# A change to a kernel

A Trainium2 kernel in raw Bass. Each change is traced through the code before it is run; then its result is given, and at the end why.

## The inputs

From the reference program:

~~~python
D_MODEL = 1024
BATCH = 1
SEQ = 256
DEPTH = 2
CHUNK = 64
MIX_DIM = D_MODEL
MLA_HEADS = 8
MLA_NOPE = 64
MLA_ROPE = 32
MLA_V = 64
Q_LORA = 384
KV_LORA = 256
Q_BLOCK = 128
ROPE_THETA = 10000.0
CA_HEADS = 8
CA_HEAD_DIM = 64
LEFT_CHUNKS = 8
REL_CLIP = 128
FFN_DIM = 3584
N_EXPERTS = 8
TOP_K = 2
EXPERT_BLOCK = 256
EPS = 1e-6
NEG_INF = -1e30
CA_DIM = CA_HEADS * CA_HEAD_DIM
IN_SPLITS = (Q_LORA, KV_LORA, MLA_ROPE, CA_DIM, CA_DIM, CA_DIM)
IN_DIM = sum(IN_SPLITS)
N_DENSE = (DEPTH + 1) // 2
N_MOE = DEPTH // 2
kernel_name = 'hybrid_mla_chunkattn_moe_encoder'
_drawn_inputs = setup_inputs
def setup_inputs(seed: int = 0) -> dict:
    key = jax.random.key(seed)
    ks = jax.random.split(key, 20)
    nrm = lambda k, shape, fan: jax.random.normal(k, shape, jnp.float32) * (fan ** -0.5)
    gain = lambda k, shape: 1.0 + 0.02 * jax.random.normal(k, shape, jnp.float32)
    return {
        'x': jax.random.normal(ks[0], (BATCH, SEQ, D_MODEL), jnp.float32),
        'attn_norm': gain(ks[1], (DEPTH, D_MODEL)),
        'w_in': nrm(ks[2], (DEPTH, D_MODEL, IN_DIM), D_MODEL),
        'q_norm': gain(ks[3], (DEPTH, Q_LORA)),
        'w_uq': nrm(ks[4], (DEPTH, Q_LORA, MLA_HEADS * (MLA_NOPE + MLA_ROPE)), Q_LORA),
        'kv_norm': gain(ks[5], (DEPTH, KV_LORA)),
        'w_ukv': nrm(ks[6], (DEPTH, KV_LORA, MLA_HEADS * (MLA_NOPE + MLA_V)), KV_LORA),
        'rel_bias': 0.1 * jax.random.normal(ks[7], (DEPTH, CA_HEADS, 2 * REL_CLIP + 1), jnp.float32),
        'w_out': nrm(ks[8], (DEPTH, MIX_DIM, D_MODEL), MIX_DIM),
        'ffn_norm': gain(ks[9], (DEPTH, D_MODEL)),
        'dense_w1': nrm(ks[10], (N_DENSE, D_MODEL, FFN_DIM), D_MODEL),
        'dense_w3': nrm(ks[11], (N_DENSE, D_MODEL, FFN_DIM), D_MODEL),
        'dense_w2': nrm(ks[12], (N_DENSE, FFN_DIM, D_MODEL), FFN_DIM),
        'w_router': nrm(ks[13], (N_MOE, D_MODEL, N_EXPERTS), D_MODEL),
        'moe_w1': nrm(ks[14], (N_MOE, N_EXPERTS, D_MODEL, FFN_DIM), D_MODEL),
        'moe_w3': nrm(ks[15], (N_MOE, N_EXPERTS, D_MODEL, FFN_DIM), D_MODEL),
        'moe_w2': nrm(ks[16], (N_MOE, N_EXPERTS, FFN_DIM, D_MODEL), FFN_DIM),
        'final_norm': gain(ks[17], (D_MODEL,)),
    }
def setup_inputs(seed=0):
    import zlib
    import numpy as np
    out = dict(_drawn_inputs(seed))
    spreads = {}
    factors = {'attn_norm': 4.894,
     'q_norm': 8.0,
     'kv_norm': 4.668,
     'rel_bias': 2.89,
     'final_norm': 8.228,
     'ffn_norm': 2.887}
    for name, (base, spread) in spreads.items():
        noise = np.random.default_rng([zlib.crc32(name.encode()), seed]).standard_normal(out[name].shape)
        drawn = base * np.exp(spread * noise) if base else spread * noise
        out[name] = __import__('jax').numpy.asarray(drawn.astype(out[name].dtype))
    for name, factor in factors.items():
        out[name] = (out[name] * factor).astype(out[name].dtype)
    return out
~~~

## The kernel

This version passes the check below. Parts that the changes do not touch are left out, as marked.

~~~python
from contextlib import ExitStack
import concourse.bass as bass
import numpy as np
from concourse import mybir
F32 = mybir.dt.float32
F32R = mybir.dt.float32r
I32 = mybir.dt.int32
ALU = mybir.AluOpType
ACT = mybir.ActivationFunctionType
AX = mybir.AxisListType
P = 128
D = 1024
SEQ = 256
TB = SEQ // P
DC = D // P
DEPTH = 2
Q_LORA, KV_LORA, ROPE = 384, 256, 32
LATENT = Q_LORA + KV_LORA
LC = LATENT // P
QC = Q_LORA // P
HEADS, HD, NOPE = 8, 64, 64
QK_MLA = NOPE + ROPE
CA = HEADS * HD
IN_DIM = LATENT + ROPE + 3 * CA
CA_Q, CA_K, CA_V = LATENT + ROPE, LATENT + ROPE + CA, LATENT + ROPE + 2 * CA
HALF = ROPE // 2
CHUNK = 64
REL = 128
FFN = 3584
EXPERTS = 8
EPS = 1e-6
NEG = -1e30
TILE = 2048
N_IN = 4
REST = IN_DIM - N_IN * 512
ATTN_TILES = 2 * N_IN + 1 + 2 + 1 + 4
UNIT = 512
UNITS = FFN // UNIT
UNIT_TILES = 6
FFN_TILES = UNIT_TILES * UNITS
RAW, HI, LO = 6, 3, 3
LEAD = 3
HEAD_STEPS = 2 * HEADS
W_OUT_ORDER = [(0, 1), (0, 0), (1, 0), (1, 1)]
SCORES = P + SEQ
NORMS = 5
PERIOD = 3 * P
PASS_SLOTS = P
C_ID, C_MASK, C_TRI, C_ONE, C_IOTA = 0, P, P + SCORES, 2 * P + SCORES, 3 * P + SCORES
C_COS = C_IOTA + P
C_SIN = C_COS + TB * HALF
C_ALL = C_SIN + TB * HALF
FIRST_TILE = {"attn0": 0, "ffn0": ATTN_TILES, "attn1": ATTN_TILES + FFN_TILES,
              "moe": 2 * ATTN_TILES + FFN_TILES}
def build(nc, t, out):
    with ExitStack() as ctx:
        def sb(name, shape, dt=F32):
            return ctx.enter_context(nc.sbuf_tensor(name, shape, dt))
        def sem(name):
            return ctx.enter_context(nc.semaphore(name))
# ... lines 61 to 64 left out
        xn = sb("xn", [P, TB, D])
        xT_hi = sb("xT_hi", [P, DC, SEQ], F32R)
        xT_lo = sb("xT_lo", [P, DC, SEQ], F32R)
        z = sb("z", [P, TB, IN_DIM])
        uT_hi = sb("uT_hi", [P, LC, SEQ], F32R)
        uT_lo = sb("uT_lo", [P, LC, SEQ], F32R)
# ... lines 71 to 85 left out
        n_ms = sb("n_ms", [P, TB])
        n_sd = sb("n_sd", [P, TB])
        n_inv = sb("n_inv", [P, NORMS, TB])
        l_ss = sb("l_ss", [P, 4])
        l_ms = sb("l_ms", [P, 4])
        l_sd = sb("l_sd", [P, 4])
# ... lines 92 to 97 left out
        chosen = sb("chosen", [P, TB, EXPERTS + 1])
        gates = sb("gates", [P, TB, EXPERTS + 1])
        pos = sb("pos", [P, TB, EXPERTS + 1])
        full = sb("full", [P, 2])
        full_i = sb("full_i", [P, 1], I32)
        ps = ctx.enter_context(nc.psum_tensor("ps", [P, 8, 512], F32))
        ext_dram = nc.dram_tensor("ext_dram", [DEPTH * HEADS, P * PERIOD], F32, kind="Internal").ap()
        ident = const[:, C_ID:C_ID + P]
        mask = const[:, C_MASK:C_MASK + SCORES]
        tri = const[:, C_TRI:C_TRI + P]
        ones = const[:, C_ONE:C_ONE + P]
        iota = const[:, C_IOTA:C_IOTA + P]
# ... lines 110 to 112 left out
        z_flat = z[:, :, :].rearrange("p b n -> p (b n)")
        silu = z_flat[:, 0:2 * UNIT].rearrange("p (b n) -> p b n", b=TB)
        hid = z_flat[:, 2 * UNIT:4 * UNIT].rearrange("p (b n) -> p b n", b=TB)
        junk = z_flat[:, 0:4 * UNIT].rearrange("p (h b n) -> p h b n", h=2, b=TB)
        y_sb = z_flat[:, 4 * UNIT:4 * UNIT + D]
        pick = z_flat[:, 6 * UNIT:6 * UNIT + SEQ].rearrange("p (b s) -> p b s", b=TB)
        pickT = z_flat[:, 6 * UNIT + SEQ:6 * UNIT + 2 * SEQ]
        landed = [sem(f"landed{i}") for i in range(RAW)]
        hi_ready = sem("hi_ready")
        lo_ready = sem("lo_ready")
# ... lines 123 to 136 left out
        norm_inv = sem("norm_inv")
# ... lines 138 to 140 left out
        xn_ready = sem("xn_ready")
# ... lines 142 to 147 left out
        tr_done = sem("tr_done")
        tr_hi = sem("tr_hi")
        tr_lo = sem("tr_lo")
# ... lines 151 to 179 left out
        gate_exp = sem("gate_exp")
        chosen_done = sem("chosen_done")
        pos_done = sem("pos_done")
        routed = sem("routed")
        pos_moved = sem("pos_moved")
        pick_done = sem("pick_done")
        ga_done = sem("ga_done")
        ga_hi = sem("ga_hi")
        ga_lo = sem("ga_lo")
        st_done = sem("st_done")
        st_out = sem("st_out")
        y_out = sem("y_out")
        sct_done = sem("sct_done")
        x_acc = sem("x_acc")
        dve_step = sem("dve_step")
# ... lines 195 to 216 left out
        def round_hi(act, n, step=0):
            act.wait_ge(landed[n % RAW], 16 * (n // RAW + 1) + 16 * (UNIT_TILES // RAW) * step)
            if n >= HI:
                act.wait_ge(used, n - HI + 1 + UNIT_TILES * step)
            w = width(n)
            nc.scalar.activation(w_hi[:, n % HI, 0:w], raw[:, n % RAW, 0:w], ACT.Copy).then_inc(hi_ready, 1)
        def split_lo(dve, n, step=0):
            dve.wait_ge(hi_ready, n + 1 + UNIT_TILES * step)
            if n >= LO:
                dve.wait_ge(used, n - LO + 1 + UNIT_TILES * step)
            w = width(n)
            nc.vector.tensor_tensor(w_lo[:, n % LO, 0:w], raw[:, n % RAW, 0:w],
                                    w_hi[:, n % HI, 0:w].bitcast(F32), ALU.subtract).then_inc(lo_ready, 1)
        def multiplied(eng, n, step=0):
            eng.wait_ge(used, n + 1 + UNIT_TILES * step)
# ... lines 232 to 235 left out
        def bank(b, n=512):
            return ps[:, b, 0:n]
        half_cols = [slice(0, D // 2), slice(D // 2, D)]
        tok = [slice(b * P, (b + 1) * P) for b in range(TB)]
        HEAD_ORDER = [(True, h) for h in range(HEADS)] + [(False, h) for h in range(HEADS)]
        def head_dims(ca):
            return HD if ca else QK_MLA
        EXPERT_STEPS = UNITS
        MOE = FIRST_TILE["moe"]
        DENSE_UNITS = TB * UNITS
        def passes(emit, eng, p):
            it0 = p * EXPERTS
            emit(eng, it0, True, False)
            with eng.Fori(it0 + 1, it0 + EXPERTS - 1) as it:
                emit(eng, it, False, False)
            emit(eng, it0 + EXPERTS - 1, False, True)
# ... lines 252 to 291 left out
                def of(name):
                    return t[name][0, bass.ds(e, 1)].rearrange("e a b -> (e a) b")
# ... lines 294 to 310 left out
        def _(pool):
            def load_gain(k):
                src = [t["attn_norm"][0:1], t["ffn_norm"][0:1], t["attn_norm"][1:2], t["ffn_norm"][1:2], t["final_norm"]][k]
                if k:
                    pool.wait_ge(xg_ready, 4 * k)
                pool.dma_start(gain[:, :], src.to_broadcast([P, D])).then_inc(gain_in, 16)
            def load_lat_gain(layer):
                if layer:
                    pool.wait_ge(lat_ready, 4 * layer)
                pool.dma_start(lat_gain[:, 0:Q_LORA], t["q_norm"][layer:layer + 1].to_broadcast([P, Q_LORA])).then_inc(lat_gain_in, 16)
                pool.dma_start(lat_gain[:, Q_LORA:LATENT], t["kv_norm"][layer:layer + 1].to_broadcast([P, KV_LORA])).then_inc(lat_gain_in, 16)
            def load_bias(layer):
                if layer:
                    pool.wait_ge(sc_out, HEAD_STEPS * layer)
                for first, base, n in ((0, 2 * REL - 1, P), (P, REL - 1, SEQ)):
                    e = ext_dram[layer * HEADS:(layer + 1) * HEADS, base:base + 1]
                    src = bass.AP(e.tensor, e.offset, [[PERIOD - 1, P], [P * PERIOD, HEADS], [1, n]])
                    pool.dma_start(bias[:, :, first:first + n], src).then_inc(bias_in, 16)
                pool.wait_ge(bias_in, 32 * (layer + 1))
                for diagonal in (0, 2 * P):
                    nc.gpsimd.memset(bias[0:CHUNK, :, diagonal + CHUNK:diagonal + P], NEG).then_inc(bias_ready, 1)
            load_gain(0)
            load_lat_gain(0)
            pool.dma_start(ext[:, REL - 1:PERIOD], t["rel_rev"][:, 0:2 * REL + 1]).then_inc(rel_in, 16)
            pool.dma_start(wr[:, :, :], t["w_router"][0].rearrange("(k p) e -> p k e", p=P)).then_inc(router_in, 16)
            pool.wait_ge(rel_in, 16)
            nc.gpsimd.tensor_copy(ext[:, 0:REL - 1], ext[:, REL - 1:REL].to_broadcast([DEPTH * HEADS, REL - 1])).then_inc(ext_done, 1)
            pool.wait_ge(ext_done, 1)
            rows = bass.AP(ext[:, :].tensor, ext[:, :].offset, [ext[:, :].ap[0], [0, P], [1, PERIOD]])
            pool.dma_start(ext_dram.rearrange("h (r d) -> h r d", r=P), rows).then_inc(ext_out, 16)
            pool.wait_ge(ext_out, 16)
            load_bias(0)
            load_gain(1)
            load_gain(2)
            load_lat_gain(1)
            load_bias(1)
            load_gain(3)
            load_gain(4)
        @block.scalar
        def _(act):
            def squares(k, h, acc=0):
                if k == 0:
                    act.wait_ge(x_in[h], 16)
                elif k < NORMS - 1:
                    act.wait_ge(x_updated, 4 * (k - 1) + TB * (h + 1))
                for b in range(TB):
                    if k == NORMS - 1:
                        act.wait_ge(x_acc, acc + TB * h + b + 1)
                    nc.scalar.activation(junk[:, h, b, :], x[:, b, half_cols[h]], ACT.Square,
                                         accum_out=n_ss[:, h, b:b + 1]).then_inc(norm_ss, 1)
            def root(k):
                act.wait_ge(norm_ms, k + 1)
                nc.scalar.activation(n_sd[:, :], n_ms[:, :], ACT.Sqrt).then_inc(norm_sd, 1)
            def transposed_hi(k, h):
                for g in (2 * h, 2 * h + 1):
                    act.wait_ge(tr_done, 4 * k + g + 1)
                    nc.scalar.activation(xT_hi[:, 2 * g:2 * g + 2, :], bank(4 * (k % 2) + g), ACT.Copy).then_inc(tr_hi, 1)
            def attention(layer):
# ... lines 369 to 407 left out
                def kv_copy(g):
                    for b in range(TB):
                        kv = bank(4 + 2 * g + b).rearrange("p (h c) -> p h c", c=2 * HD)
                        nc.scalar.activation(k_mla[:, b, 4 * g:4 * g + 4, 0:NOPE], kv[:, :, 0:HD], ACT.Copy)
                        v = v_mla[:, b, :].rearrange("p (h c) -> p h c", c=HD)
                        nc.scalar.activation(v[:, 4 * g:4 * g + 4, :], kv[:, :, HD:2 * HD], ACT.Copy).then_inc(kv_out, 1)
                multiplied(act, n0 + 2 * N_IN + 3)
                for s in range(HEAD_STEPS + 4):
                    i = HEAD_STEPS * layer + s
                    if s < HEAD_STEPS:
# ... lines 418 to 451 left out
                squares(next_norm, 1)
                transposed_hi(next_norm, 1)
                root(next_norm)
            def ffn(n, step, u0, blocks, extra=None, cut=False, xtra_end=None, k_norm=None, ending=None):
                def silu_of(f, st=None):
                    multiplied(act, n + 1 if st is None else n + 5, step if st is None else st)
                    for b in range(blocks):
                        act.wait_ge(hid_done, u0 + blocks * f + b + 1 - blocks) if not _is_zero(u0, f) else None
                        scale = 1.0 if k_norm is None else n_inv[:, k_norm, b:b + 1]
                        nc.scalar.activation(silu[:, b, :], bank(b), ACT.Silu, scale=scale).then_inc(silu_done, 1)
                def hidden_hi(f):
                    for b in range(blocks):
                        act.wait_ge(ht_done, u0 + blocks * f + b + 1)
                        nc.scalar.activation(uT_hi[:, 0:4, tok[b]],
                                             bank(2 + b).rearrange("p (k s) -> p k s", s=P), ACT.Copy).then_inc(ht_hi, 1)
                round_hi(act, n + 3, step)
                if k_norm is not None:
                    act.wait_ge(norm_inv, k_norm + 1)
                silu_of(0)
                for j in (4, 5, 6):
                    round_hi(act, n + j, step)
                if extra:
                    extra()
                hidden_hi(0)
                def unit(f, st, tail):
                    round_hi(act, n + 7, st)
                    round_hi(act, n + 8, st)
                    silu_of(f, st)
                    for j in (9, 10, 11, 12)[:4 - tail]:
                        round_hi(act, n + j, st)
                    hidden_hi(f)
                with act.Fori(1, UNITS - 1) as f:
                    unit(f, step + f - 1, 0)
                unit(UNITS - 1, step + UNITS - 2, 1 if cut else 0)
                if xtra_end:
                    xtra_end()
                if ending:
                    ending(lambda j: round_hi(act, n + 7 + j, step + UNITS - 1))
                elif not cut:
                    round_hi(act, n + 7, step + UNITS - 1)
                    round_hi(act, n + 8, step + UNITS - 1)
            def gathered_hi(it):
                for g in range(2):
                    act.wait_ge(ga_done, 2 * it + g + 1)
                    nc.scalar.activation(xT_hi[:, 4 * g:4 * g + 4, 0:P], bank(1 + 2 * g).rearrange("p (k s) -> p k s", s=P),
                                         ACT.Copy).then_inc(ga_hi, 1)
            def expert(act, it, first, last):
                def pick_copy():
                    if not first:
                        act.wait_ge(sct_done, 4 * it)
                    act.wait_ge(st_done, it + 1)
                    nc.scalar.activation(pickT, ps[:, 6, 0:SEQ], ACT.Copy).then_inc(st_out, 1)
                def gather_next():
                    if not last:
                        gathered_hi(it + 1)
                ffn(MOE, EXPERT_STEPS * it, DENSE_UNITS + UNITS * it, 1, extra=pick_copy, cut=last, xtra_end=gather_next)
                if last:
                    nc.scalar.activation(n_sd[:, :], n_ms[:, :], ACT.Sqrt)
                act.wait_ge(y_half, it + 2)
                if not first:
                    act.wait_ge(sct_done, 4 * it)
                for g in range(2):
                    if g == 1:
                        multiplied(act, MOE + 5, EXPERT_STEPS * it + UNITS - 1)
                    nc.scalar.activation(y_sb[:, 512 * g:512 * g + 512], bank(4 + g), ACT.Copy).then_inc(y_out, 1)
            def renew(round_next):
                round_next(0)
                squares(2, 0)
                transposed_hi(2, 0)
                round_next(1)
                squares(2, 1)
                transposed_hi(2, 1)
                root(2)
# ... lines 525 to 534 left out
            act.wait_ge(router_in, 16)
            nc.scalar.activation(wr_parts[:, :, 0, :], wr[:, :, :], ACT.Copy).then_inc(rw_hi, 1)
            attention(1)
            act.wait_ge(gate_exp_in, 1)
            nc.scalar.activation(r1[:, 5, :], r1[:, 4, :], ACT.Exp).then_inc(gate_exp, 1)
            gathered_hi(0)
            passes(expert, act, 0)
            act.wait_ge(routed, 1)
            more = act.value_load(full_i[0:1, 0:1], min_val=0, max_val=1)
            with act.If(more == 1):
# ... lines 545 to 558 left out
        def _(dve):
            chain = [0]
            def link(ins):
                chain[0] += 1
                ins.then_inc(dve_step, 1)
                dve.wait_ge(dve_step, chain[0])
# ... lines 565 to 702 left out
            def ffn(n, step, u0, blocks, extra=None, cut=False, xtra_end=None, mid=None, k_norm=None, ending=None):
                def hidden(f, st=None):
                    multiplied(dve, n + 3 if st is None else n + 7, step if st is None else st)
                    for b in range(blocks):
                        dve.wait_ge(silu_done, u0 + blocks * f + b + 1)
                        if not _is_zero(u0, f):
                            dve.wait_ge(ht_done, u0 + blocks * f + b + 1 - blocks)
                        if k_norm is None:
                            ins = nc.vector.tensor_tensor(hid[:, b, :], bank(2 + b), silu[:, b, :], ALU.mult)
                        else:
                            ins = nc.vector.scalar_tensor_tensor(hid[:, b, :], bank(2 + b), n_inv[:, k_norm, b:b + 1],
                                                                 silu[:, b, :], ALU.mult, ALU.mult)
                        ins.then_inc(hid_done, 1)
                def hidden_lo(f):
                    for b in range(blocks):
                        dve.wait_ge(ht_hi, u0 + blocks * f + b + 1)
                        nc.vector.tensor_tensor(uT_lo[:, 0:4, tok[b]], bank(2 + b).rearrange("p (k s) -> p k s", s=P),
                                                uT_hi[:, 0:4, tok[b]].bitcast(F32), ALU.subtract).then_inc(ht_lo, 1)
                for j in (3, 4, 5, 6):
                    split_lo(dve, n + j, step)
                hidden(0)
                if extra:
                    extra()
                hidden_lo(0)
                def unit(f, st, tail):
                    for j in (7, 8, 9, 10):
                        split_lo(dve, n + j, st)
                    hidden(f, st)
                    for j in (11, 12)[:2 - tail]:
                        split_lo(dve, n + j, st)
                    hidden_lo(f)
                with dve.Fori(1, UNITS - 1) as f:
                    unit(f, step + f - 1, 0)
                if mid:
                    mid()
                unit(UNITS - 1, step + UNITS - 2, 1 if cut else 0)
                if xtra_end:
                    xtra_end()
                if ending:
                    ending(lambda j: split_lo(dve, n + 7 + j, step + UNITS - 1))
                elif not cut:
                    split_lo(dve, n + 7, step + UNITS - 1)
                    split_lo(dve, n + 8, step + UNITS - 1)
            def route():
                L, idx, first, left = (rt[:, i] for i in range(4))
                oh1, oh2, tmp = (rt[:, i] for i in range(4, 7))
                io = bass.AP(iota.tensor, iota.offset, [iota.ap[0], [0, TB], [1, EXPERTS]])
                def per_token(i):
                    v = r1[:, i, :]
                    return bass.AP(v.tensor, v.offset, [v.ap[0], v.ap[1], [0, EXPERTS]])
                dve.wait_ge(logit_done, 1)
                for b in range(TB):
                    ins = nc.vector.tensor_scalar(tmp[:, b, :], ps[:, b, EXPERTS:2 * EXPERTS], n_inv[:, 3, b:b + 1], None, ALU.mult)
                link(ins)
                for b in range(TB):
                    ins = nc.vector.scalar_tensor_tensor(L[:, b, :], ps[:, b, 0:EXPERTS], n_inv[:, 3, b:b + 1], tmp[:, b, :],
                                                         ALU.mult, ALU.add)
                link(ins)
                def top(src, value, onehot):
                    link(nc.vector.tensor_reduce(r1[:, value, :], src, AX.X, ALU.max))
                    link(nc.vector.tensor_tensor(tmp, src, per_token(value), ALU.is_equal))
                    link(nc.vector.scalar_tensor_tensor(idx, tmp, -float(EXPERTS), io, ALU.mult, ALU.add))
                    link(nc.vector.tensor_reduce(r1[:, 2, :], idx, AX.X, ALU.min))
                    link(nc.vector.tensor_tensor(onehot, idx, per_token(2), ALU.is_equal))
                top(L, 0, oh1)
                link(nc.vector.tensor_scalar(first, oh1, -1.0, 1.0, ALU.mult, ALU.add))
                link(nc.vector.tensor_tensor(left, L, first, ALU.mult))
                link(nc.vector.scalar_tensor_tensor(left, oh1, -3e38, left, ALU.mult, ALU.add))
                top(left, 1, oh2)
                link(nc.vector.tensor_tensor(chosen[:, :, 0:EXPERTS], oh1, oh2, ALU.add))
                nc.vector.memset(chosen[:, :, EXPERTS:EXPERTS + 1], 0.0).then_inc(chosen_done, 1)
                nc.vector.tensor_tensor(r1[:, 4, :], r1[:, 1, :], r1[:, 0, :], ALU.subtract).then_inc(gate_exp_in, 1)
                dve.wait_ge(gate_exp, 1)
                link(nc.vector.tensor_scalar(r1[:, 6, :], r1[:, 5, :], 1.0, None, ALU.add))
                link(nc.vector.reciprocal(r1[:, 7, :], r1[:, 6, :]))
                link(nc.vector.tensor_tensor(r1[:, 3, :], r1[:, 5, :], r1[:, 7, :], ALU.mult))
                link(nc.vector.tensor_tensor(tmp, oh1, per_token(7), ALU.mult))
                link(nc.vector.tensor_tensor(first, oh2, per_token(3), ALU.mult))
                link(nc.vector.tensor_tensor(gates[:, :, 0:EXPERTS], tmp, first, ALU.add))
                dve.wait_ge(pos_done, 1)
                nc.vector.memset(pos[:, :, EXPERTS:EXPERTS + 1], 0.0)
                cnt = ps[:, 2, 0:3 * EXPERTS]
                nc.vector.tensor_copy(pos[:, :, 0:EXPERTS], cnt[:, 0:TB * EXPERTS].rearrange("p (b e) -> p b e", b=TB))
                link(nc.vector.tensor_reduce(full[:, 0:1], cnt[:, 2 * EXPERTS:3 * EXPERTS], AX.X, ALU.max))
                link(nc.vector.tensor_scalar(full_i[:, :], full[:, 0:1], float(PASS_SLOTS), None, ALU.is_gt))
                nc.vector.memset(full[:, 1:2], 0.0).then_inc(routed, 1)
            def make_pick(it, p, e):
                for b in range(TB):
                    src = iota
                    ins = nc.vector.tensor_scalar(pick[:, b, :], src, pos[:, b, bass.ds(e, 1)],
                                                  chosen[:, b, bass.ds(e, 1)], ALU.is_equal, ALU.mult)
                ins.then_inc(pick_done, 1)
            def gathered_lo(it):
                for g in range(2):
                    dve.wait_ge(ga_hi, 2 * it + g + 1)
                    nc.vector.tensor_tensor(xT_lo[:, 4 * g:4 * g + 4, 0:P], bank(1 + 2 * g).rearrange("p (k s) -> p k s", s=P),
                                            xT_hi[:, 4 * g:4 * g + 4, 0:P].bitcast(F32), ALU.subtract).then_inc(ga_lo, 1)
            def accumulate(it, e):
                for g in range(2):
                    for b in range(TB):
                        dve.wait_ge(sct_done, 4 * it + 2 * g + b + 1)
                        if not (isinstance(it, int) and it == 0):
                            dve.wait_ge(x_acc, 4 * it)
                        cols = slice(512 * g, 512 * g + 512)
                        src = bank(6 + g) if b == 0 else bank(1 + 2 * g)
                        nc.vector.scalar_tensor_tensor(x[:, b, cols], src, gates[:, b, bass.ds(e, 1)], x[:, b, cols],
                                                       ALU.mult, ALU.add).then_inc(x_acc, 1)
            def expert_of(p):
                def expert(dve, it, first, last):
                    e = it - p * EXPERTS
                    def previous():
                        if not first:
                            accumulate(it - 1, e - 1)
                    def pick_next():
                        if not last:
                            dve.wait_ge(st_done, it + 1)
                            make_pick(it + 1, p, e + 1)
                    def gather_next():
                        if not last:
                            gathered_lo(it + 1)
                    ffn(MOE, EXPERT_STEPS * it, DENSE_UNITS + UNITS * it, 1, extra=previous, cut=last,
                        xtra_end=gather_next, mid=pick_next)
                return expert
            def renew(split_next):
                split_next(0)
                dve.wait_ge(y_half, 1)
                add_half(2, 0)
                gain_half(2, 0)
                multiplied(dve, FIRST_TILE["attn1"] - 1)
                add_half(2, 1)
                transposed_lo(2, 0)
                gain_half(2, 1)
                split_next(1)
                transposed_lo(2, 1)
                inverse_rms(2)
# ... lines 838 to 846 left out
            attention(0)
            dve.wait_ge(norm_inv, 2)
            ffn(FIRST_TILE["ffn0"], 0, 0, TB, k_norm=1, ending=renew)
            dve.wait_ge(rw_hi, 1)
            nc.vector.tensor_tensor(wr_parts[:, :, 1, :], wr[:, :, :], wr_parts[:, :, 0, :].bitcast(F32), ALU.subtract).then_inc(rw_lo, 1)
            attention(1)
            dve.wait_ge(norm_inv, 4)
            dve.wait_ge(tr_done, 16)
            for b in range(TB):
                ins = nc.vector.tensor_scalar(xn[:, b, :], xn[:, b, :], n_inv[:, 3, b:b + 1], None, ALU.mult)
            ins.then_inc(xn_ready, 1)
            route()
            dve.wait_ge(routed, 1)
            make_pick(0, 0, 0)
            gathered_lo(0)
            passes(expert_of(0), dve, 0)
            accumulate(EXPERTS - 1, EXPERTS - 1)
            dve.wait_ge(x_acc, 4 * EXPERTS)
            more = dve.value_load(full_i[0:1, 0:1], min_val=0, max_val=1)
            with dve.If(more == 1):
# ... lines 867 to 882 left out
        def _(pe):
            def tile_ready(n, step=0):
                pe.wait_ge(lo_ready, n + 1 + UNIT_TILES * step)
            def transpose_x(k, h):
                pe.wait_ge(xg_ready, 4 * k + TB * (h + 1))
                for g in (2 * h, 2 * h + 1):
                    for c in range(2):
                        for b in range(TB):
                            last = nc.tensor.transpose(ps[:, 4 * (k % 2) + g, c * SEQ + b * P:c * SEQ + (b + 1) * P],
                                                       xn[:, b, (2 * g + c) * P:(2 * g + c + 1) * P], ident)
                    last.then_inc(tr_done, 1)
            def multiply(n, step, cols, acts, k0, outs, first, last, between=None):
                tile_ready(n, step)
                hi, lo = hi_of(n, cols), lo_of(n, cols)
                K = hi.shape[1]
# ... lines 898 to 1013 left out
                    n += 1
                    if (g, half) == (1, 0):
                        transpose_x(k_norm + 1, 0)
            def ffn(n, step, u0, blocks, extra=None, xtra_end=None, y_wait=None, k_norm=None, gathered=None):
                def up(n, st, first_bank, free, f):
                    if not _is_zero(u0, f):
                        pe.wait_ge(free, u0 + blocks * f)
                    start = k_norm is not None and isinstance(f, int) and f == 0 and first_bank == 0
                    for half in range(2):
                        if start:
                            pe.wait_ge(tr_lo, 4 * k_norm + 2 * (half + 1))
                        if gathered is not None and isinstance(f, int) and f == 0 and first_bank == 0:
                            pe.wait_ge(ga_lo, 2 * gathered + half + 1)
                        multiply(n + half, st, 512, xT, 4 * half, [bank(first_bank + b) for b in range(blocks)], half == 0, half == 1,
                                 between=(lambda: transpose_x(k_norm, 1)) if start and half == 0 else None)
                def transpose_hidden(f):
                    for b in range(blocks):
                        pe.wait_ge(hid_done, u0 + blocks * f + b + 1)
                        for k in range(4):
                            last = nc.tensor.transpose(ps[:, 2 + b, k * P:(k + 1) * P], hid[:, b, k * P:(k + 1) * P], ident)
                        last.then_inc(ht_done, 1)
                def down(n, st, f, first, last):
                    pe.wait_ge(ht_lo, u0 + blocks * (f + 1))
                    for half in range(2):
                        down_tile(n + half, st, half, first and half == 0, last and half == 1)
                def down_tile(n, st, half, first, last):
                    tile_ready(n, st)
                    hi, lo = hi_of(n, D), lo_of(n, D)
                    order = [(b, k, g) for b in range(blocks) for k in range(2) for g in range(2)]
                    by_half = last
                    if by_half:
                        order = [(b, k, g) for g in range(2) for b in range(blocks) for k in range(2)]
                    for b, k, g in order:
                        o = bank(4 + 2 * g + b) if blocks == TB else bank(4 + g)
                        ins = product(o, uT_hi[:, 2 * half + k, tok[b]], uT_lo[:, 2 * half + k, tok[b]],
                                      hi[:, k, 512 * g:512 * g + 512], lo[:, k, 512 * g:512 * g + 512],
                                      first and k == 0, last and k == 1)
                        if by_half and (g, b, k) == (0, blocks - 1, 1):
                            ins.then_inc(y_half, 1)
                    ins.then_inc(used, 1)
                up(n, step, 0, silu_done, 0)
                up(n + 2, step, 2, ht_lo, 0)
                if extra:
                    extra()
                transpose_hidden(0)
                if y_wait:
                    y_wait()
                def unit(f, st, first):
                    up(n + 4, st, 0, silu_done, f)
                    up(n + 6, st, 2, ht_lo, f)
                    down(n + 8, st, f - 1, first, False)
                    transpose_hidden(f)
                unit(1, step, True)
                with pe.Fori(2, UNITS) as f:
                    unit(f, step + f - 1, False)
                if xtra_end:
                    xtra_end()
                down(n + 4, step + UNITS - 1, UNITS - 1, False, True)
            def gather(it):
                pe.wait_ge(xn_ready, 1)
                pe.wait_ge(pick_done, it + 1)
                for c in range(DC):
                    for b in range(TB):
                        last = nc.tensor.matmul(ps[:, 1 + 2 * (c // 4), (c % 4) * P:(c % 4 + 1) * P], xn[:, b, c * P:(c + 1) * P],
                                                pick[:, b, :], start=(b == 0), stop=(b == TB - 1))
                    if c % 4 == 3:
                        last.then_inc(ga_done, 1)
            def scatter(it):
                pe.wait_ge(st_out, it + 1)
                for g in range(2):
                    pe.wait_ge(y_out, 2 * it + g + 1)
                    for b in range(TB):
                        o = bank(6 + g) if b == 0 else bank(1 + 2 * g)
                        nc.tensor.matmul(o, pickT[:, b * P:(b + 1) * P], y_sb[:, 512 * g:512 * g + 512],
                                         start=True, stop=True).then_inc(sct_done, 1)
            def expert(pe, it, first, last):
                def between():
                    if not first:
                        scatter(it - 1)
                        pe.wait_ge(x_acc, 4 * it - 3)
                    for b in range(TB):
                        ins = nc.tensor.transpose(ps[:, 6, b * P:(b + 1) * P], pick[:, b, :], ident)
                    ins.then_inc(st_done, 1)
                def gather_next():
                    if not last:
                        if not first:
                            pe.wait_ge(x_acc, 4 * it)
                        gather(it + 1)
                def y_free():
                    if not first:
                        pe.wait_ge(y_out, 2 * it)
                ffn(MOE, EXPERT_STEPS * it, DENSE_UNITS + UNITS * it, 1, extra=between, xtra_end=gather_next, y_wait=y_free, gathered=it)
                if last:
                    scatter(it)
            pe.wait_ge(const_in, 16)
# ... lines 1109 to 1112 left out
            transpose_x(2, 0)
            attention(1)
            def logits(h):
                pe.wait_ge(tr_lo, 12 + 2 * (h + 1))
                for b in range(TB):
                    for c in range(4 * h, 4 * h + 4):
                        for i, a in enumerate((xT_hi, xT_lo)):
                            ins = nc.tensor.matmul(bank(b, 2 * EXPERTS), a[:, c, tok[b]], wr_parts[:, c, :, :].rearrange("p i e -> p (i e)"),
                                                   start=(c == 0 and i == 0), stop=(c == DC - 1 and i == 1))
                return ins
# ... lines 1123 to 1127 left out
            first, second = chosen[:, 0, 0:EXPERTS], chosen[:, 1, 0:EXPERTS]
            nc.tensor.matmul(ps[:, 2, 0:EXPERTS], tri, first, start=True, stop=True)
            nc.tensor.matmul(ps[:, 2, EXPERTS:2 * EXPERTS], ones, first, start=True, stop=False)
            nc.tensor.matmul(ps[:, 2, EXPERTS:2 * EXPERTS], tri, second, start=False, stop=True)
            nc.tensor.matmul(ps[:, 2, 2 * EXPERTS:3 * EXPERTS], ones, first, start=True, stop=False)
            nc.tensor.matmul(ps[:, 2, 2 * EXPERTS:3 * EXPERTS], ones, second, start=False, stop=True).then_inc(pos_done, 1)
            pe.wait_ge(routed, 1)
            gather(0)
            passes(expert, pe, 0)
            more = pe.value_load(full_i[0:1, 0:1], min_val=0, max_val=1)
            with pe.If(more == 1):
                pe.wait_ge(x_acc, 4 * EXPERTS)
                gather(EXPERTS)
                passes(expert, pe, 1)
def _is_zero(u0, f):
    return isinstance(u0, int) and u0 == 0 and isinstance(f, int) and f == 0
def _constants():
# ... lines 1145 to 1156 left out
_INS = ["x", "attn_norm", "w_in", "q_norm", "w_uq", "kv_norm", "w_ukv", "w_out", "ffn_norm",
        "dense_w1", "dense_w3", "dense_w2", "w_router", "moe_w1", "moe_w3", "moe_w2"]
def kernel(**inputs):
# ... lines 1160 to 1166 left out
    t = {n: nc.dram_tensor(f"in_{n}", a.shape, mybir.dt.from_np(a.dtype), kind="ExternalInput").ap() for n, a in arrays.items()}
    out = nc.dram_tensor("out_y", (1, SEQ, D), F32, kind="ExternalOutput").ap()
# ... lines 1169 to 1172 left out
~~~

## The check

Each version is built for the chip and then run in the instruction-level simulator with its race detector on. The run must end, and the outputs must be finite and agree with the reference within bounds. A version can fail by a data race, a semaphore race, a deadlock, NaN or inf, wrong values, a read of memory that it has not written, or a refusal by the build. The simulator fills memory that was never written with NaN and refuses most reads of bytes that still belong to an earlier tile.

## Change 1, to the kernel above

~~~diff
--- before.py
+++ after.py
@@ -114,9 +114,10 @@
         silu = z_flat[:, 0:2 * UNIT].rearrange("p (b n) -> p b n", b=TB)
         hid = z_flat[:, 2 * UNIT:4 * UNIT].rearrange("p (b n) -> p b n", b=TB)
         junk = z_flat[:, 0:4 * UNIT].rearrange("p (h b n) -> p h b n", h=2, b=TB)
-        y_sb = z_flat[:, 4 * UNIT:4 * UNIT + D]
+        y_hi = [a[:, 0:4, P:SEQ] for a in (uT_hi, xT_hi)]
+        y_lo = [a[:, 0:4, P:SEQ] for a in (uT_lo, xT_lo)]
         pick = z_flat[:, 6 * UNIT:6 * UNIT + SEQ].rearrange("p (b s) -> p b s", b=TB)
-        pickT = z_flat[:, 6 * UNIT + SEQ:6 * UNIT + 2 * SEQ]
+        pickT = uT_hi[:, LC - 1, :]
         landed = [sem(f"landed{i}") for i in range(RAW)]
         hi_ready = sem("hi_ready")
         lo_ready = sem("lo_ready")
@@ -180,6 +181,7 @@
         gate_exp = sem("gate_exp")
         chosen_done = sem("chosen_done")
         pos_done = sem("pos_done")
+        counted = sem("counted")
         routed = sem("routed")
         pos_moved = sem("pos_moved")
         pick_done = sem("pick_done")
@@ -188,7 +190,8 @@
         ga_lo = sem("ga_lo")
         st_done = sem("st_done")
         st_out = sem("st_out")
-        y_out = sem("y_out")
+        y_hi_out = sem("y_hi_out")
+        y_lo_out = sem("y_lo_out")
         sct_done = sem("sct_done")
         x_acc = sem("x_acc")
         dve_step = sem("dve_step")
@@ -346,6 +349,10 @@
             load_bias(1)
             load_gain(3)
             load_gain(4)
+            pool.wait_ge(norm_inv, 4)
+            pool.wait_ge(tr_done, 16)
+            for b in range(TB):
+                nc.gpsimd.tensor_scalar(xn[:, b, :], xn[:, b, :], n_inv[:, 3, b:b + 1], None, ALU.mult).then_inc(xn_ready, 1)
         @block.scalar
         def _(act):
             def squares(k, h, acc=0):
@@ -411,6 +418,7 @@
                         nc.scalar.activation(k_mla[:, b, 4 * g:4 * g + 4, 0:NOPE], kv[:, :, 0:HD], ACT.Copy)
                         v = v_mla[:, b, :].rearrange("p (h c) -> p h c", c=HD)
                         nc.scalar.activation(v[:, 4 * g:4 * g + 4, :], kv[:, :, HD:2 * HD], ACT.Copy).then_inc(kv_out, 1)
+                nc.scalar.activation(l_sd[:, :], l_ms[:, :], ACT.Exp)
                 multiplied(act, n0 + 2 * N_IN + 3)
                 for s in range(HEAD_STEPS + 4):
                     i = HEAD_STEPS * layer + s
@@ -452,7 +460,7 @@
                 squares(next_norm, 1)
                 transposed_hi(next_norm, 1)
                 root(next_norm)
-            def ffn(n, step, u0, blocks, extra=None, cut=False, xtra_end=None, k_norm=None, ending=None):
+            def ffn(n, step, u0, blocks, cut=False, mid=None, xtra_end=None, k_norm=None, ending=None):
                 def silu_of(f, st=None):
                     multiplied(act, n + 1 if st is None else n + 5, step if st is None else st)
                     for b in range(blocks):
@@ -470,19 +478,23 @@
                 silu_of(0)
                 for j in (4, 5, 6):
                     round_hi(act, n + j, step)
-                if extra:
-                    extra()
                 hidden_hi(0)
-                def unit(f, st, tail):
+                def unit(f, st, last):
                     round_hi(act, n + 7, st)
                     round_hi(act, n + 8, st)
                     silu_of(f, st)
-                    for j in (9, 10, 11, 12)[:4 - tail]:
+                    for j in (9, 10, 11):
                         round_hi(act, n + j, st)
+                    if not last:
+                        round_hi(act, n + 12, st)
                     hidden_hi(f)
+                    if last and not cut:
+                        round_hi(act, n + 12, st)
                 with act.Fori(1, UNITS - 1) as f:
-                    unit(f, step + f - 1, 0)
-                unit(UNITS - 1, step + UNITS - 2, 1 if cut else 0)
+                    unit(f, step + f - 1, False)
+                if mid:
+                    mid()
+                unit(UNITS - 1, step + UNITS - 2, True)
                 if xtra_end:
                     xtra_end()
                 if ending:
@@ -504,7 +516,7 @@
                 def gather_next():
                     if not last:
                         gathered_hi(it + 1)
-                ffn(MOE, EXPERT_STEPS * it, DENSE_UNITS + UNITS * it, 1, extra=pick_copy, cut=last, xtra_end=gather_next)
+                ffn(MOE, EXPERT_STEPS * it, DENSE_UNITS + UNITS * it, 1, cut=last, mid=pick_copy, xtra_end=gather_next)
                 if last:
                     nc.scalar.activation(n_sd[:, :], n_ms[:, :], ACT.Sqrt)
                 act.wait_ge(y_half, it + 2)
@@ -513,7 +525,7 @@
                 for g in range(2):
                     if g == 1:
                         multiplied(act, MOE + 5, EXPERT_STEPS * it + UNITS - 1)
-                    nc.scalar.activation(y_sb[:, 512 * g:512 * g + 512], bank(4 + g), ACT.Copy).then_inc(y_out, 1)
+                    nc.scalar.activation(y_hi[g], bank(4 + g).rearrange("p (k s) -> p k s", s=P), ACT.Copy).then_inc(y_hi_out, 1)
             def renew(round_next):
                 round_next(0)
                 squares(2, 0)
@@ -537,6 +549,7 @@
             attention(1)
             act.wait_ge(gate_exp_in, 1)
             nc.scalar.activation(r1[:, 5, :], r1[:, 4, :], ACT.Exp).then_inc(gate_exp, 1)
+            nc.scalar.activation(n_sd[:, :], n_ms[:, :], ACT.Silu)
             gathered_hi(0)
             passes(expert, act, 0)
             act.wait_ge(routed, 1)
@@ -718,24 +731,28 @@
                         dve.wait_ge(ht_hi, u0 + blocks * f + b + 1)
                         nc.vector.tensor_tensor(uT_lo[:, 0:4, tok[b]], bank(2 + b).rearrange("p (k s) -> p k s", s=P),
                                                 uT_hi[:, 0:4, tok[b]].bitcast(F32), ALU.subtract).then_inc(ht_lo, 1)
-                for j in (3, 4, 5, 6):
+                for j in (3, 4, 5):
                     split_lo(dve, n + j, step)
                 hidden(0)
+                split_lo(dve, n + 6, step)
+                hidden_lo(0)
                 if extra:
                     extra()
-                hidden_lo(0)
-                def unit(f, st, tail):
+                def unit(f, st, last):
                     for j in (7, 8, 9, 10):
                         split_lo(dve, n + j, st)
                     hidden(f, st)
-                    for j in (11, 12)[:2 - tail]:
-                        split_lo(dve, n + j, st)
+                    split_lo(dve, n + 11, st)
+                    if not last:
+                        split_lo(dve, n + 12, st)
                     hidden_lo(f)
+                    if last and not cut:
+                        split_lo(dve, n + 12, st)
                 with dve.Fori(1, UNITS - 1) as f:
-                    unit(f, step + f - 1, 0)
+                    unit(f, step + f - 1, False)
                 if mid:
                     mid()
-                unit(UNITS - 1, step + UNITS - 2, 1 if cut else 0)
+                unit(UNITS - 1, step + UNITS - 2, True)
                 if xtra_end:
                     xtra_end()
                 if ending:
@@ -743,6 +760,11 @@
                 elif not cut:
                     split_lo(dve, n + 7, step + UNITS - 1)
                     split_lo(dve, n + 8, step + UNITS - 1)
+            def make_pick(it, p, e):
+                for b in range(TB):
+                    ins = nc.vector.tensor_scalar(pick[:, b, :], iota, pos[:, b, bass.ds(e, 1)],
+                                                  chosen[:, b, bass.ds(e, 1)], ALU.is_equal, ALU.mult)
+                ins.then_inc(pick_done, 1)
             def route():
                 L, idx, first, left = (rt[:, i] for i in range(4))
                 oh1, oh2, tmp = (rt[:, i] for i in range(4, 7))
@@ -765,9 +787,7 @@
                     link(nc.vector.tensor_reduce(r1[:, 2, :], idx, AX.X, ALU.min))
                     link(nc.vector.tensor_tensor(onehot, idx, per_token(2), ALU.is_equal))
                 top(L, 0, oh1)
-                link(nc.vector.tensor_scalar(first, oh1, -1.0, 1.0, ALU.mult, ALU.add))
-                link(nc.vector.tensor_tensor(left, L, first, ALU.mult))
-                link(nc.vector.scalar_tensor_tensor(left, oh1, -3e38, left, ALU.mult, ALU.add))
+                link(nc.vector.scalar_tensor_tensor(left, oh1, -3e38, L, ALU.mult, ALU.add))
                 top(left, 1, oh2)
                 link(nc.vector.tensor_tensor(chosen[:, :, 0:EXPERTS], oh1, oh2, ALU.add))
                 nc.vector.memset(chosen[:, :, EXPERTS:EXPERTS + 1], 0.0).then_inc(chosen_done, 1)
@@ -781,17 +801,13 @@
                 link(nc.vector.tensor_tensor(gates[:, :, 0:EXPERTS], tmp, first, ALU.add))
                 dve.wait_ge(pos_done, 1)
                 nc.vector.memset(pos[:, :, EXPERTS:EXPERTS + 1], 0.0)
-                cnt = ps[:, 2, 0:3 * EXPERTS]
-                nc.vector.tensor_copy(pos[:, :, 0:EXPERTS], cnt[:, 0:TB * EXPERTS].rearrange("p (b e) -> p b e", b=TB))
-                link(nc.vector.tensor_reduce(full[:, 0:1], cnt[:, 2 * EXPERTS:3 * EXPERTS], AX.X, ALU.max))
+                cnt = ps[:, 2, 0:TB * EXPERTS]
+                link(nc.vector.tensor_copy(pos[:, :, 0:EXPERTS], cnt.rearrange("p (b e) -> p b e", b=TB)))
+                make_pick(0, 0, 0)
+                dve.wait_ge(counted, 1)
+                link(nc.vector.tensor_reduce(full[:, 0:1], ps[:, 6, 0:EXPERTS], AX.X, ALU.max))
                 link(nc.vector.tensor_scalar(full_i[:, :], full[:, 0:1], float(PASS_SLOTS), None, ALU.is_gt))
                 nc.vector.memset(full[:, 1:2], 0.0).then_inc(routed, 1)
-            def make_pick(it, p, e):
-                for b in range(TB):
-                    src = iota
-                    ins = nc.vector.tensor_scalar(pick[:, b, :], src, pos[:, b, bass.ds(e, 1)],
-                                                  chosen[:, b, bass.ds(e, 1)], ALU.is_equal, ALU.mult)
-                ins.then_inc(pick_done, 1)
             def gathered_lo(it):
                 for g in range(2):
                     dve.wait_ge(ga_hi, 2 * it + g + 1)
@@ -822,6 +838,12 @@
                             gathered_lo(it + 1)
                     ffn(MOE, EXPERT_STEPS * it, DENSE_UNITS + UNITS * it, 1, extra=previous, cut=last,
                         xtra_end=gather_next, mid=pick_next)
+                    for g in range(2):
+                        dve.wait_ge(y_hi_out, 2 * it + g + 1)
+                        if g == 0 and not first:
+                            dve.wait_ge(sct_done, 4 * it)
+                        nc.vector.tensor_tensor(y_lo[g], bank(4 + g).rearrange("p (k s) -> p k s", s=P), y_hi[g].bitcast(F32),
+                                                ALU.subtract).then_inc(y_lo_out, 1)
                 return expert
             def renew(split_next):
                 split_next(0)
@@ -851,13 +873,8 @@
             nc.vector.tensor_tensor(wr_parts[:, :, 1, :], wr[:, :, :], wr_parts[:, :, 0, :].bitcast(F32), ALU.subtract).then_inc(rw_lo, 1)
             attention(1)
             dve.wait_ge(norm_inv, 4)
-            dve.wait_ge(tr_done, 16)
-            for b in range(TB):
-                ins = nc.vector.tensor_scalar(xn[:, b, :], xn[:, b, :], n_inv[:, 3, b:b + 1], None, ALU.mult)
-            ins.then_inc(xn_ready, 1)
             route()
             dve.wait_ge(routed, 1)
-            make_pick(0, 0, 0)
             gathered_lo(0)
             passes(expert_of(0), dve, 0)
             accumulate(EXPERTS - 1, EXPERTS - 1)
@@ -1014,7 +1031,7 @@
                     n += 1
                     if (g, half) == (1, 0):
                         transpose_x(k_norm + 1, 0)
-            def ffn(n, step, u0, blocks, extra=None, xtra_end=None, y_wait=None, k_norm=None, gathered=None):
+            def ffn(n, step, u0, blocks, extra=None, mid=None, xtra_end=None, y_wait=None, k_norm=None, gathered=None):
                 def up(n, st, first_bank, free, f):
                     if not _is_zero(u0, f):
                         pe.wait_ge(free, u0 + blocks * f)
@@ -1064,13 +1081,15 @@
                     down(n + 8, st, f - 1, first, False)
                     transpose_hidden(f)
                 unit(1, step, True)
+                if mid:
+                    mid()
                 with pe.Fori(2, UNITS) as f:
                     unit(f, step + f - 1, False)
                 if xtra_end:
                     xtra_end()
                 down(n + 4, step + UNITS - 1, UNITS - 1, False, True)
             def gather(it):
-                pe.wait_ge(xn_ready, 1)
+                pe.wait_ge(xn_ready, TB)
                 pe.wait_ge(pick_done, it + 1)
                 for c in range(DC):
                     for b in range(TB):
@@ -1081,16 +1100,18 @@
             def scatter(it):
                 pe.wait_ge(st_out, it + 1)
                 for g in range(2):
-                    pe.wait_ge(y_out, 2 * it + g + 1)
+                    pe.wait_ge(y_lo_out, 2 * it + g + 1)
                     for b in range(TB):
-                        o = bank(6 + g) if b == 0 else bank(1 + 2 * g)
-                        nc.tensor.matmul(o, pickT[:, b * P:(b + 1) * P], y_sb[:, 512 * g:512 * g + 512],
-                                         start=True, stop=True).then_inc(sct_done, 1)
+                        o = (bank(6 + g) if b == 0 else bank(1 + 2 * g)).rearrange("p (k s) -> p k s", s=P)
+                        nc.tensor.matmul(o, pickT[:, b * P:(b + 1) * P], y_hi[g], start=True, stop=False)
+                        nc.tensor.matmul(o, pickT[:, b * P:(b + 1) * P], y_lo[g], start=False, stop=True).then_inc(sct_done, 1)
             def expert(pe, it, first, last):
-                def between():
+                def scatter_last():
                     if not first:
                         scatter(it - 1)
-                        pe.wait_ge(x_acc, 4 * it - 3)
+                def transpose_pick():
+                    if not first:
+                        pe.wait_ge(x_acc, 4 * it)
                     for b in range(TB):
                         ins = nc.tensor.transpose(ps[:, 6, b * P:(b + 1) * P], pick[:, b, :], ident)
                     ins.then_inc(st_done, 1)
@@ -1101,8 +1122,8 @@
                         gather(it + 1)
                 def y_free():
                     if not first:
-                        pe.wait_ge(y_out, 2 * it)
-                ffn(MOE, EXPERT_STEPS * it, DENSE_UNITS + UNITS * it, 1, extra=between, xtra_end=gather_next, y_wait=y_free, gathered=it)
+                        pe.wait_ge(y_lo_out, 2 * it)
+                ffn(MOE, EXPERT_STEPS * it, DENSE_UNITS + UNITS * it, 1, extra=scatter_last, mid=transpose_pick, xtra_end=gather_next, y_wait=y_free, gathered=it)
                 if last:
                     scatter(it)
             pe.wait_ge(const_in, 16)
@@ -1113,9 +1134,9 @@
             transpose_x(2, 0)
             attention(1)
             def logits(h):
-                pe.wait_ge(tr_lo, 12 + 2 * (h + 1))
-                for b in range(TB):
-                    for c in range(4 * h, 4 * h + 4):
+                for c in range(4 * h, 4 * h + 4):
+                    pe.wait_ge(tr_lo, 12 + c // 2 + 1)
+                    for b in range(TB):
                         for i, a in enumerate((xT_hi, xT_lo)):
                             ins = nc.tensor.matmul(bank(b, 2 * EXPERTS), a[:, c, tok[b]], wr_parts[:, c, :, :].rearrange("p i e -> p (i e)"),
                                                    start=(c == 0 and i == 0), stop=(c == DC - 1 and i == 1))
@@ -1128,12 +1149,12 @@
             first, second = chosen[:, 0, 0:EXPERTS], chosen[:, 1, 0:EXPERTS]
             nc.tensor.matmul(ps[:, 2, 0:EXPERTS], tri, first, start=True, stop=True)
             nc.tensor.matmul(ps[:, 2, EXPERTS:2 * EXPERTS], ones, first, start=True, stop=False)
-            nc.tensor.matmul(ps[:, 2, EXPERTS:2 * EXPERTS], tri, second, start=False, stop=True)
-            nc.tensor.matmul(ps[:, 2, 2 * EXPERTS:3 * EXPERTS], ones, first, start=True, stop=False)
-            nc.tensor.matmul(ps[:, 2, 2 * EXPERTS:3 * EXPERTS], ones, second, start=False, stop=True).then_inc(pos_done, 1)
-            pe.wait_ge(routed, 1)
+            nc.tensor.matmul(ps[:, 2, EXPERTS:2 * EXPERTS], tri, second, start=False, stop=True).then_inc(pos_done, 1)
+            nc.tensor.matmul(ps[:, 6, 0:EXPERTS], ones, first, start=True, stop=False)
+            nc.tensor.matmul(ps[:, 6, 0:EXPERTS], ones, second, start=False, stop=True).then_inc(counted, 1)
             gather(0)
             passes(expert, pe, 0)
+            pe.wait_ge(routed, 1)
             more = pe.value_load(full_i[0:1, 0:1], min_val=0, max_val=1)
             with pe.If(more == 1):
                 pe.wait_ge(x_acc, 4 * EXPERTS)
~~~

### Trace

1. Hunks in order.
- `y_sb` becomes `y_hi`/`y_lo`: views `[:, 0:4, 128:256]` of `uT_hi`, `xT_hi` / `uT_lo`, `xT_lo`. `pickT` becomes `uT_hi[:, 4, :]` (F32R).
- New semaphores `counted`, `y_hi_out`, `y_lo_out`; `y_out` goes.
- The `xn *= n_inv[:,3]` scaling moves from DVE to Pool; `xn_ready` counts to 2.
- ACT: added `Exp` into `l_sd`, added `Silu` into `n_sd`; `pick_copy` moves to `mid`; `round_hi(n+12)` moves after `hidden_hi` in the last unit; y copy goes to `y_hi`.
- DVE: `split_lo` and `hidden_lo` reorder, `extra` after `hidden_lo(0)`; `make_pick(0)` moves into `route`; `left` in one instruction; totals read from bank 6; new `y_lo` subtraction.
- PE: `mid` added; scatter in two matmuls; pick transpose after unit 1; `logits` loops swap; totals to bank 6; `routed` wait moves behind the passes.

2. Aliasing. In MoE `blocks`=1, so `hidden_hi` writes `uT_hi[:,0:4,0:128]` and `gathered_hi` writes `xT_hi[:,4g:4g+4,0:128]`. The y views use columns 128:256, and `pickT` uses chunk 4 (LC=5). All are disjoint. `logits` last reads `xT[:, c, 128:256]`; the first `y_hi[1]` write follows `multiplied(act, MOE+5, 6)`, a completion of far later matmuls, and matmuls complete in order. Rewrites for expert `it` wait `sct_done >= 4*it` on ACT and DVE. Shapes: out [128,4,128], moving [128,4,128], 512 columns, one bank. ACT writes F32R as with `xT_hi`; both matmul operands are F32R.

3. Pool scaling. It waits `norm_inv>=4` and `tr_done>=16`, as DVE did; operands are SBUF only. `gather` waits `xn_ready>=2`, the full count. `load_gain(4)` before it waits `xg_ready>=16`, raised in `attention(1)`. The later write of `xn` for norm 4 is left out.

4. `Exp` into `l_sd`. It stands after `kv_copy`'s definition; the projections that precede it depend on the latents, which depend on DVE's read of `l_sd`. `l_ms` is written by then. The ACT lines 369 to 407 are left out, so the wait on `l_ms` and the earlier `Sqrt` write to `l_sd` cannot be checked. `l_ms` is a mean square before gains, of order 4.9²≈24; exp(24) is finite.

5. `Silu` into `n_sd`. The previous write is `root(3)`; DVE's reciprocal reads it before `norm_inv` 4, DVE waits `norm_inv>=4` before `route`, and ACT waits `gate_exp_in` from `route`. Ordered. The next write to `n_sd` is the existing `Sqrt` in `expert` with `last`. The `Silu` carries no increment, but eight experts of ACT instructions with waited increments lie between, and the ScalarE queue is strict FIFO. Closed.

6. Weight ring, with T(k)=n+k. `round_hi(j)` needs `used` of tile j−3. First unit: DVE splits 3,4,5, then `hidden(0)` needs tile n+3 used. Split 5 needs tile n+2 used, which PE reaches after `ht_lo>=u0` from the previous expert. Then split 6, `hidden_lo(0)`, needing PE's `transpose_hidden(0)`, which follows `scatter(it-1)`. That scatter needs `y_lo_out` 2it (DVE, end of the previous expert) and `st_out>=it` (ACT mid of it−1). No cycle. Last unit, st=step+5: tile n+12 needs tile n+9 used (`down(f-1)`), done before `transpose_hidden(6)`. PE's final `down` uses n+4+6·6=n+40, n+41, that is n+10, n+11 at st; n+12 is the next expert's first tile. Increments stay in tile order, and `cut` still drops n+12.

7. Does the later `accumulate` collide on banks 1 and 3? PE order for it≥1: `up` bank 0, `up` bank 2, `scatter(it-1)` into banks 6,1,7,3, `transpose_hidden` bank 2. With one block the ffn uses banks 0,2,4,5 only. Banks 1 and 3 were read by `gathered_lo(it)`, waited through `ga_lo` 2it+2 in the first `up`. They were read by `accumulate(it-2)` too, covered by `x_acc>=4*(it-1)` in the previous expert's `transpose_pick`. For the last expert, `scatter(7)` follows `x_acc>=28` in `transpose_pick` and `st_out>=8`, so bank 6 is read out. `transpose_pick` waits `x_acc>=4*it`; DVE's `accumulate(it-1)` follows `hidden_lo(0)` and needs only `sct_done`. PE's unit 1 needs DVE's `hidden(1)`, which comes after the accumulate. No cycle.

8. Pick chain. PE `st_done` it+1 comes after unit 1; ACT and DVE wait for it after unit 5. `pick_copy` waits `sct_done>=4*it` before overwriting `pickT`. `make_pick(it+1)` follows `st_done`, which follows `gather(it)` on PE. Bank 6 at it=0: DVE's `tensor_reduce` of `ps[:,6,0:8]` precedes `gathered_lo(0)`, with links and the `routed` wait; PE waits `ga_lo`. Closed. The totals write bank 6 after `chosen_done` (wait left out); `transposed_lo(3,·)` reads banks 4 to 7, covered by `tr_lo>=16` at c=6 (12+3+1).

9. Banks 4 and 5. ACT reads bank 4 after `y_half`, DVE after `y_hi_out` 2it+1; by then ACT moves to bank 5, DVE to bank 5 after 2it+2. PE's next `down` waits `y_lo_out>=2*it`. `y_half` fires after the last g=0 write, so bank 4 is finished. DVE's tail before it, splits n+7, n+8 at step+6, need tiles n+40, n+41 used: final `down`, which needs `ht_lo` only, after `gather(it+1)`, whose `pick_done` comes at DVE mid. Free of cycles.

10. Removed `pe.wait_ge(routed, 1)`. `gather(0)` writes banks 1 and 3 after `pick_done>=1`. DVE's reads of logits in banks 0,1 are linked far earlier; the copy from bank 2 is linked. Closed for PSUM. `logits`: two banks, one group each, `start` at c=0,i=0 per bank. `left`: L−3e38 stays finite and lowest.

11. `make_pick(0,0,0)` inside `route`: are its inputs ordered? It reads `pos[:,b,0]`, linked copy, and `chosen[:,b,0]`, linked add. Column 8 memsets are not read. `pick` lies in `z_flat[3072:3328]`; the last users of those columns are PE transposes in `attention(1)`, before `logit_done`. `link` inside `route` is outside hardware loops, and the count is by Python. `gates` is read in `accumulate`, linked.

12. Second pass. The count maximum over 128 decides it; lines 545 to 558 and 867 to 882 are left out and unchanged by the diff. `y_out` is no longer defined; its printed uses are all replaced. In pass 1 `first` skips the `sct_done` waits at it=8; PE waits `x_acc>=32`, which follows `sct_done` 32, and ACT and DVE reach their y writes only through `ga_done`. Ordered.

13. Weighing. No fault follows from the printed lines. The riskiest new accesses are the `y_hi`/`y_lo` aliases, closed by `sct_done>=4*it`, and bank 6, closed by `x_acc>=4*it`. The open points are the unlinked `Exp` into `l_sd`, whose neighbours are unseen, and the F32R 3-D matmul operands at build. A pass is expected.

Verdict before the run: it passes the check (chance of passing: 72 in 100).

### Result

The version passed the check.

## Why change 1 passed

A near version failed with a data race:

~~~text
PsumBankConflict: PSUM bank conflict (core 0): DVE READ(ps) and the earlier PE WRITE(ps) both use PSUM bank 2, partitions 0-31, and nothing orders them: the earlier instruction is PE instruction #2329 and engine DVE is only synchronized with PE instructions through #2327.
Prior Instruction I-6075 :  PE Matmult out=[dt.float32@ps_set+1040:[[4096, 128], [1, 8]]] in=[dt.float32@chosen_set+9:[[18, 128], [1, 8]], dt.float32@const_set+640:[[960, 128], [1, 128]]] start_tensor_calc=False stop_tensor_calc=True tile_size=(128, 128) tile_position=(0, 0)  update:S[counted]++1
[cut]
~~~

From that version to this one:

~~~diff
--- before.py
+++ after.py
@@ -802,9 +802,9 @@
                 dve.wait_ge(pos_done, 1)
                 nc.vector.memset(pos[:, :, EXPERTS:EXPERTS + 1], 0.0)
-                cnt = ps[:, 2, 0:3 * EXPERTS]
-                link(nc.vector.tensor_copy(pos[:, :, 0:EXPERTS], cnt[:, 0:TB * EXPERTS].rearrange("p (b e) -> p b e", b=TB)))
+                cnt = ps[:, 2, 0:TB * EXPERTS]
+                link(nc.vector.tensor_copy(pos[:, :, 0:EXPERTS], cnt.rearrange("p (b e) -> p b e", b=TB)))
                 make_pick(0, 0, 0)
                 dve.wait_ge(counted, 1)
-                link(nc.vector.tensor_reduce(full[:, 0:1], cnt[:, 2 * EXPERTS:3 * EXPERTS], AX.X, ALU.max))
+                link(nc.vector.tensor_reduce(full[:, 0:1], ps[:, 6, 0:EXPERTS], AX.X, ALU.max))
                 link(nc.vector.tensor_scalar(full_i[:, :], full[:, 0:1], float(PASS_SLOTS), None, ALU.is_gt))
                 nc.vector.memset(full[:, 1:2], 0.0).then_inc(routed, 1)
@@ -1151,6 +1151,6 @@
             nc.tensor.matmul(ps[:, 2, EXPERTS:2 * EXPERTS], ones, first, start=True, stop=False)
             nc.tensor.matmul(ps[:, 2, EXPERTS:2 * EXPERTS], tri, second, start=False, stop=True).then_inc(pos_done, 1)
-            nc.tensor.matmul(ps[:, 2, 2 * EXPERTS:3 * EXPERTS], ones, first, start=True, stop=False)
-            nc.tensor.matmul(ps[:, 2, 2 * EXPERTS:3 * EXPERTS], ones, second, start=False, stop=True).then_inc(counted, 1)
+            nc.tensor.matmul(ps[:, 6, 0:EXPERTS], ones, first, start=True, stop=False)
+            nc.tensor.matmul(ps[:, 6, 0:EXPERTS], ones, second, start=False, stop=True).then_inc(counted, 1)
             gather(0)
             passes(expert, pe, 0)
~~~

The weakest place is PSUM around the routing counts. The change moves `pos_done` up to the third count matmul, and DVE copies `ps[:, 2, 0:TB * EXPERTS]` into `pos` on that wait alone. Two totals matmuls follow on PE. In the near version they wrote `ps[:, 2, 2 * EXPERTS:3 * EXPERTS]`, columns 16 to 23, while the copy read columns 0 to 15 of the same bank.

The message fits this. The prior instruction is the matmul with `update:S[counted]++1`, #2329, at offset 1040 = 2·512 + 16. DVE is synchronized only through #2327, two instructions earlier, which is the `pos_done` matmul. The DVE read is not printed; it must be the `tensor_copy`, the only DVE read of `ps` between the waits on `pos_done` and `counted`, since the reduce sits behind `dve.wait_ge(counted, 1)`.

The rule comes from the Trainium skill, "PSUM — Partial Sum Buffer": two engines on one bank and quadrant collide even at disjoint columns, so guards go by bank. The message agrees. Before the change `pos_done` rode on the last of the five matmuls, which covered bank 2.

The passing version sends the totals to `ps[:, 6, 0:EXPERTS]`. Bank 2 then gets no PE write after `pos_done` until the first expert's `up` into bank 2, which follows the `up` that waits on `ga_lo`, raised after the linked copy. The read of bank 6 waits on `counted`.

The trace in hindsight. Steps 8 and 10 came closest: they ordered bank 6 and the linked copy from bank 2, but never said that the earlier `pos_done` is safe only because the totals left bank 2. Step 10's "two banks, one group each" for `logits` holds, but its "Removed" is wrong: as step 1 says, the `routed` wait moved behind the passes. Step 7's "With one block the ffn uses banks 0,2,4,5 only" holds for the ffn body. Two "only" claims are false but harmless: in step 7 `accumulate(it-1)` also waits on `x_acc`, which DVE itself raised earlier, and in step 9 the final `down` also waits on `lo_ready` through `tile_ready`, for tiles DVE split in the last unit. Step 4 guessed the size of `l_ms` and rested on left-out lines, as did step 8 (`chosen_done` wait), step 3 and step 12. The pass settles, for the build and simulator, the `Exp` into `l_sd` and the F32R 3-D matmul operands; the chip was not run.

To carry over. When a completion increment moves to an earlier matmul, list every later matmul that the waiter no longer covers and check that none writes the PSUM bank the waiter reads, even at other columns.
